# A change to a kernel

A Trainium2 kernel in raw Bass. Each change is traced through the code before it is run; then its result is given, and at the end why.

## The inputs

From the reference program:

~~~python
D_MODEL = 1024
BATCH = 1
SEQ = 512
DEPTH = 1
GRID_W = 64
CTX_LEN = 256
D_MIX = D_MODEL
GLA_WIDTH = D_MIX // 2
GLA_HEADS = 4
GLA_DV = GLA_WIDTH // GLA_HEADS
GLA_DK = GLA_DV // 2
GLA_QK = GLA_HEADS * GLA_DK
GLA_LOWRANK = 16
GLA_TAU = 16.0
GLA_CHUNK = 64
SC_WIDTH = D_MIX - GLA_WIDTH
D_FF = 2816
EPS = 1e-6
COL_K = 0
COL_V = COL_K + GLA_QK
COL_AF = COL_V + GLA_WIDTH
COL_AB = COL_AF + GLA_LOWRANK
COL_Q = COL_AB + GLA_LOWRANK
COL_OG = COL_Q + GLA_QK
COL_SB = COL_OG + GLA_WIDTH
COL_SC = COL_SB + SC_WIDTH
COL_SX = COL_SC + SC_WIDTH
D_IN = COL_SX + SC_WIDTH
POOL_WINDOWS = (2, 4, 8, 16)
N_POOL_GROUPS = len(POOL_WINDOWS)
POOL_WIDTH = D_MODEL
POOL_GROUP = POOL_WIDTH // N_POOL_GROUPS
HEAD_DIM = 64
N_Q_HEADS = D_MODEL // HEAD_DIM
N_KV_HEADS = 2
GQA_GROUP = N_Q_HEADS // N_KV_HEADS
WINDOW = 128
BLOCK = 128
ROPE_DIM = HEAD_DIM // 4
ROPE_THETA = 500000.0
Q_WIDTH = N_Q_HEADS * HEAD_DIM
KV_WIDTH = N_KV_HEADS * HEAD_DIM
CONV_WIDTH = 3
def setup_inputs(seed=0):
    out = dict(first_inputs(seed))
    for name, value in second_inputs(seed + 1).items():
        if name != "x":
            out[name + "_2"] = value
    return out
def setup_inputs(seed=0):
    import zlib
    import numpy as np
    out = dict(_drawn_inputs(seed))
    spreads = {}
    factors = {'b_af': 3.888,
     'b_ab': 5.084,
     'g_head': 3.786,
     'b_sc': 8.0,
     'b_cf': 8.0,
     'attn_norm_2': 2.886,
     'b_gate_2': 3.86,
     'q_norm_2': 8.0,
     'k_norm_2': 8.0,
     'sinks_2': 52.571,
     'conv_b_2': 5.133,
     'ffn_norm_2': 3.351}
    for name, (base, spread) in spreads.items():
        noise = np.random.default_rng([zlib.crc32(name.encode()), seed]).standard_normal(out[name].shape)
        drawn = base * np.exp(spread * noise) if base else spread * noise
        out[name] = jnp.asarray(drawn.astype(out[name].dtype))
    for name, factor in factors.items():
        out[name] = (out[name] * factor).astype(out[name].dtype)
    return out
~~~

## The kernel

This version passes the check below. Parts that the changes do not touch are left out, as marked.

~~~python
import concourse.bass as bass
from concourse import mybir
from contextlib import ExitStack
import numpy as np
F32 = mybir.dt.float32
F32R = mybir.dt.float32r
I32 = mybir.dt.int32
ALU = mybir.AluOpType
ACT = mybir.ActivationFunctionType
AX = mybir.AxisListType
P = 128
D = 1024
T = 512
TC = 256
KT = D // P
EPS = 1e-6
GH, DK, DV = 4, 64, 128
TAU = 16.0
CHUNKS = T // P
# ... lines 20 to 22 left out
GRID = 64
ROWS = T // GRID
QH, HD = 16, 64
KV = 2
NQK = QH + KV
HALF_ROPE = 8
BLOCKS = T // P
POOL_WINDOWS = (2, 4, 8, 16)
COL_K, COL_V, COL_AF, COL_Q, COL_OG = 0, 256, 768, 800, 1056
# ... lines 32 to 34 left out
PAR_ROWS = [("b_ada", 48), ("g_pre_mix", 8), ("g_post_mix", 8), ("g_pre_ffn", 8), ("g_post_ffn", 8),
# ... lines 36 to 40 left out
for _name, _n in PAR_ROWS:
    if _name:
        PAR[_name] = _at
    _at += _n
PAR_TILES = -(-_at // P)
# ... lines 46 to 52 stand in the diff
LEVELS = [64, 32, 16, 8, 4, 2, 1]
def shape_constants():
    c = np.zeros((P, CONST_COLS), np.float32)
    put = lambda name, a: c.__setitem__((slice(None), slice(CONST[name], CONST[name] + a.shape[-1])), a)
    i = np.arange(P)
# ... lines 58 to 64 left out
    band = (k[None, :] <= i[:, None] + P) & (i[:, None] + P - k[None, :] < P)
    put("band", np.where(band, 0.0, -1e30))
    s = np.where(i < DK, 1.0 / TAU, -1.0 / TAU)[:, None]
    put("sign", s)
    put("nsign", -s)
    put("eps", np.full((P, 1), EPS))
# ... lines 71 to 76 stand in the diff
    put("inv_count", np.broadcast_to(n, (P, n.size)))
    return c
def shape_masks():
    i = np.arange(P)
# ... lines 81 to 85 left out
    for _ in range(3):
# ... lines 87 to 90 left out
class Order:
    def __init__(self, engine, semaphore):
        self.engine, self.semaphore, self.count, self.loop = engine, semaphore, 0, None
    def done(self, instruction):
        instruction.then_inc(self.semaphore, 1)
        self.count += 1
# ... lines 97 to 103 left out
def build_program(nc, a, out):
    ctx = ExitStack()
    scope = [ctx]
    def sb(name, shape, dt=F32):
        return scope[-1].enter_context(nc.sbuf_tensor(name, shape, dt))
    held = [0]
    def region(kb, *groups):
        made = {}
        for group in groups:
            with ExitStack() as g:
                used = 0
                for name, shape, dt in group:
                    made[name] = g.enter_context(nc.sbuf_tensor(name, shape, dt))
                    used += int(np.prod(shape[1:])) * (1 if dt == mybir.dt.uint8 else 4)
                assert used <= kb * 1024, (group[0][0], used / 1024)
        held[0] += 1
        sb(f"region_{held[0]}", [P, kb * 256])
        return made
    xT = sb("xT", [P, KT, T])
    cst = sb("cst", [P, CONST_COLS])
    masks = sb("masks", [P, len(LEVELS), P], I32)
    par = sb("par", [P, PAR_TILES * P])
# ... lines 126 to 132 stand in the diff
    dec = sb("dec", [P, GH, ALL_CHUNKS])
    small = sb("small", [P, 96])
    head_eps = sb("head_eps", [P, BLOCKS])
    token_root, token_rinv = sb("token_root", [P, 7, 4]), sb("token_rinv", [P, 7, 4])
    head_root, head_rinv = sb("head_root", [P, CHUNKS, GH]), sb("head_rinv", [P, CHUNKS, GH])
    head_norms = sb("head_norms", [P, 2, HD])
    sinks = sb("sinks", [P, QH])
    positions = sb("positions", [P, BLOCKS], I32)
# ... lines 141 to 143 left out
    H = region(32, [("h_hi", [P, KT, T], F32R), ("h_lo", [P, KT, T], F32R)], [("result", [P, BLOCKS, D], F32)],
               [("mo2", [P, KT, T], F32)])
    h_hi, h_lo, result, mo2 = H["h_hi"], H["h_lo"], H["result"], H["mo2"]
    N = region(14, [("norm_sq", [P, 2, T], F32), ("norm_acc", [P, T], F32), ("norm_root", [P, T], F32),
# ... lines 148 to 152 left out
    M = {}
    with ExitStack() as mix1:
# ... lines 155 to 157 left out
        M |= region(44, [("ada_first", [P, 5, KT, 2 * P], F32)],
                    [("p1", [P, GH, T], F32), ("p2", [P, GH, T], F32), ("G", [P, ALL_CHUNKS, 512], F32),
                     ("SS", [P, CHUNKS, 512], F32), ("ada", [P, 2, 2, 512], F32)],
                    [("yg_hi", [P, 4, T], F32R), ("yg_lo", [P, 4, T], F32R), ("og", [P, GH, T], F32)])
        M |= region(2, [("ada_acc_0", [P, 512], F32)])
        M |= region(24, [("x_tok", [P, ALL_CHUNKS, D], F32)],
# ... lines 164 to 170 stand in the diff
        scope.append(ffn1)
        M |= region(88, [("f_hi", [P, FT, T], F32R), ("f_lo", [P, FT, T], F32R)])
        M |= region(8, [("f_acc", [P, 2, T], F32), ("f_act", [P, 2, T], F32)])
# ... lines 174 to 185 left out
    norm_sq, norm_acc, norm_root, norm_rinv, norm_t, g_e, g_z, g_att, g_qe, ada_acc_1, kd, v2, pt_sb, o_tok = N.values()
    hc_hi, hc_lo, ys_hi, ys_lo, p1, p2, yg_hi, yg_lo = (M[k] for k in (
        "hc_hi", "hc_lo", "ys_hi", "ys_lo", "p1", "p2", "yg_hi", "yg_lo"))
    x_tok, v_tok, B, mo, G, og, SS, ctxT, k_ctx, s_tmp, oT, ada = (M[k] for k in (
# ... lines 190 to 196 stand in the diff
    ps = ctx.enter_context(nc.psum_tensor("ps", [P, 8, 512], F32))
    def const(name, n=1, rows=P):
        return cst[0:rows, CONST[name]:CONST[name] + n]
    def column(name, i=0, n=1):
        return par[:, bass.ds(PAR[name] + i, n)]
# ... lines 202 to 210 stand in the diff
    sems = {}
    def S(name):
        if name not in sems:
            sems[name] = ctx.enter_context(nc.semaphore(name))
        return sems[name]
    def columns(w, first):
        return lambda i: (w[0:D, bass.ds(first + P * i, P)].rearrange("(k p) m -> p k m", p=P), KT)
# ... lines 218 to 228 left out
    w_in, w_in2 = a["w_in"], a["w_in_2"]
# ... lines 230 to 247 left out
    FIRST, at = {}, 0
    for name, n, _, _ in PHASES:
# ... lines 250 to 252 left out
    ADA_PAIRS, FIRST_SLOTS = 8, 5
    ADA_PIECES = 32
    raw_loaded = [S(f"raw_loaded_{s}") for s in range(4)]
    ada_first_loaded = [S(f"ada_first_loaded_{s}") for s in range(FIRST_SLOTS)]
# ... lines 257 to 262 left out
        return range(0, PIECE_SLOTS) if u == 3 else range(min(4 * u - 11, ADA_PIECES), min(4 * u - 7, ADA_PIECES)) if u > 3 else ()
    def load_par_rows(engine, half):
        engine.wait_ge(S("rows_cleared"), 1)
# ... lines 266 to 271 stand in the diff
    TILED = [3]
    ADDS = {0: 7, 1: 7, 2: 6, 4: 6, 5: 7, 6: 7}
    def added(k, n):
# ... lines 275 to 281 left out
    HEAD_PARTS = [slice(0, QH // 2), slice(QH // 2, QH), slice(QH, NQK)]
# ... lines 283 to 306 left out
    def _(sp):
        def load_unit(u, slot, source):
            src, n = source
            if not isinstance(u, int) or u >= 4:
                sp.wait_ge(S("lo_split"), u - 3)
            used = n * src.shape[-1]
            sp.dma_start(raw[:, slot, 0:used].rearrange("p (k m) -> p k m", k=n), src).then_inc(raw_loaded[slot], 16)
        def load_ada(n):
            if n >= PIECE_SLOTS:
                sp.wait_ge(S("ada_added"), 2 * (n - PIECE_SLOTS) + 2)
# ... lines 317 to 332 stand in the diff
                if period == 1:
                    return source(turn * 4 + r)
# ... lines 335 to 345 stand in the diff
                    for r in range(12):
                        load_unit(turn * 12 + (u0 + r), (u0 + r) % 4, source(turn * 4 + r // 3, r % 3))
                continue
# ... lines 349 to 354 left out
        for n, (k0, k1, t0, t1) in enumerate(OUT_GROUPS):
            sp.wait_ge(S("result_copied"), n + 1)
            cols = slice(k0 * P, k1 * P)
            sp.dma_start(out[t0 * P:(t1 + 1) * P, cols].rearrange("(t p) d -> p t d", p=P), result[:, t0:t1 + 1, cols])\
                .then_inc(S("stored"), 16)
        sp.wait_ge(S("stored"), 16 * len(OUT_GROUPS))
    @block.gpsimd
    def _(pool):
        HEAD_COLUMNS = 16
        def split(u, slot, loads):
# ... lines 365 to 368 left out
            pool.tensor_tensor(w_hi[:, slot % 2, 0:HEAD_COLUMNS], few, const("ones", HEAD_COLUMNS), ALU.mult).then_inc(S("hi_split"), 1)
            pool.tensor_scalar(w_hi[:, slot % 2, HEAD_COLUMNS:], raw[:, slot, HEAD_COLUMNS:], 1.0, 0.0, ALU.mult, ALU.add)\
                .then_inc(S("hi_split"), 1)
# ... lines 372 to 378 stand in the diff
                for u in range(first, first + 4):
                    split(turn * 4 + u, u % 4, turn * 16 + 16 * (u // 4 + 1))
            for u in range(first + 4 * turns, end):
                split(u, u % 4, 16 * (u // 4 + 1))
        def residual_odd():
            for m in range(1, KT, 2):
                pool.wait_ge(S("branch_normed"), m + 1)
                pool.tensor_tensor(xT[:, m, :], xT[:, m, :], norm_t[:, 1, :], ALU.add).then_inc(S("x_ready_pool"), 1)
# ... lines 387 to 398 left out
    def _(pe):
# ... lines 400 to 405 left out
        def channels(dst, slot, hi, lo, tiles=range(KT), first=0, last=KT - 1):
            for k in tiles:
                mm = triple(dst, w_hi[:, slot, k * P:(k + 1) * P], w_lo[:, slot, k * P:(k + 1) * P],
                            hi[:, k, :], lo[:, k, :], k == first, k == last)
            return mm
        def tokens(dst, slot, hi, lo, k, k_unit, width, t, first, last):
# ... lines 412 to 420 stand in the diff
                        continue
                    if n == 0:
                        pe.wait_ge(*h_done(i, k))
                    elif k == 0:
                        wait_unit(u + 1)
# ... lines 426 to 436 stand in the diff
            if chunk == 0:
                pe.wait_ge(S("proj_copied"), 8)
            for i in range(4):
                mm = nc.tensor.matmul(ps[:, 1, 4 * chunk + i:4 * chunk + i + 1], ada_acc[chunk % 2][:, i * P:(i + 1) * P],
                                      const("ones"), start=True, stop=True)
            mm.then_inc(S("ada_out"), 1)
# ... lines 443 to 450 stand in the diff
                for t in range(n // P):
                    mm = nc.tensor.matmul(ps[:, stat_bank(k), t:t + 1], norm_sq[:, (KT - 1) % 2, t * P:(t + 1) * P], const("mean"),
                                          start=False, stop=True, skip_group_check=True)
            mm.then_inc(S("norm_ss"), 1)
        def spread(k, n, done):
            pe.wait_ge(S("norm_inverted"), SUMMED.index(k) + 1)
            for t in range(n // P):
                mm = nc.tensor.matmul(ps[:, stat_bank(k), t * P:(t + 1) * P], token_rinv[:, k, t:t + 1].broadcast_to([P, P]),
                                      const("ident", P), start=True, stop=True)
            mm.then_inc(S(done), 1)
        def sum_tiles(k, bank_free):
            pe.wait_ge(*bank_free)
            for m in range(KT):
# ... lines 464 to 509 stand in the diff
                pe.wait_ge(S("gw_loaded"), 64)
            if c >= 2:
                pe.wait_ge(S("gate_min"), c - 1)
            nc.tensor.matmul(ps[:, 4 + c % 2, :], al[:, c * P:(c + 1) * P], gw[:, :], start=True, stop=True)\
# ... lines 514 to 525 left out
        def of_ctx(u, bank):
            for k in range(KT):
                if u == 0:
# ... lines 529 to 536 stand in the diff
        for c in range(3):
            gates(c)
        wait_unit(2)
        channels(ps[:, 0, :], 0, h_hi, h_lo)
# ... lines 541 to 543 left out
        pe.wait_ge(S("mod_ready"), 1)
        pe.wait_ge(S("norm_scaled"), 2 * KT)
        for u in (3, 4):
            wait_unit(u)
            channels(ps[:, 3 + u, :], u % 2, h_hi, h_lo).then_inc(S("units_done"), 1)
# ... lines 549 to 565 left out
        def branch(tile, part):
            n, half = part // 2, part % 2
            u = FIRST["branch"] + 4 * tile + n
            if half == 0:
# ... lines 570 to 574 left out
                elif n == 1:
                    pe.wait_ge(S("mod_ready"), 2)
# ... lines 577 to 607 left out
        def level(c, n):
# ... lines 609 to 611 left out
            pe.wait_ge(S("z_ready"), 2 * step + 2)
            if step >= 1:
# ... lines 614 to 621 stand in the diff
            mm.then_inc(S("level_mm"), 1)
        def diagonal(c):
# ... lines 624 to 629 left out
        def outputs(c):
            pe.wait_ge(S("att_taken"), taken(LV * c + LV - 1))
            pe.wait_ge(S("qe_ready"), 2 * (c + 1))
            pe.wait_ge(S("states_done"), CHUNKS)
            for h in range(GH):
                cols = slice(h * P, (h + 1) * P)
# ... lines 636 to 649 left out
        def out_tile(name, m, hi, lo, ready):
# ... lines 651 to 654 left out
            for k in range(4):
                if m == 0:
                    pe.wait_ge(S("y_ready"), ready + k + 1)
                at = k * 256 + (m % 2) * P
# ... lines 659 to 664 left out
        for c in range(CHUNKS):
            for n in range(LV):
# ... lines 667 to 669 left out
                elif n >= 2:
                    if n == 2:
                        pe.wait_ge(S("branch_act"), 2 * CHUNKS)
                        pe.wait_ge(S("branch_dve"), 3 * CHUNKS)
# ... lines 674 to 687 left out
        pe.wait_ge(S("head_scaled"), CHUNKS)
# ... lines 689 to 694 left out
        sum_tiles(3, (S("rinv_ready"), 3))
        def ffn(i, up, down, modulation, between):
# ... lines 697 to 701 left out
            for r in (2, 3):
# ... lines 703 to 708 left out
                channels(ps[:, r, :], (f + r) % 2, h_hi, h_lo).then_inc(S("units_done"), 1)
# ... lines 710 to 737 left out
        def token_units(name, n_k, width, bank, first_wait, after=lambda i: None):
# ... lines 739 to 771 left out
        def turn_heads(n):
# ... lines 773 to 776 left out
            for r in range(4):
                src = qkv[:, n // 2, (4 * (n % 2) + r) * P:(4 * (n % 2) + r + 1) * P] if n < 8 else \
                    kd[:, r, (n - 8) * P:(n - 7) * P]
                mm = nc.tensor.transpose(ps[:, 2 + n % 2, r * P:(r + 1) * P], src, const("ident", P))
# ... lines 781 to 803 left out
        for i in range(2):
            u = FIRST["wpool"] + i
            wait_unit(u)
            for n in range(4):
# ... lines 808 to 811 left out
                for kk in range(2):
                    at = ((g % 2) * 2 + kk) * 256 + m * P
# ... lines 814 to 818 left out
        def scores(s):
# ... lines 820 to 825 left out
            for i in range(4):
                h = 4 * g + i
                rows = slice((h % 2) * HD, (h % 2) * HD + HD)
                dst = ps[:, 2 + i % 2, (i // 2) * 256 + (0 if n else P):(i // 2) * 256 + 256]
# ... lines 830 to 832 left out
        def turn_probs(s):
# ... lines 834 to 841 left out
            for i in range(4):
                for half in halves(n):
                    at = (i % 2) * 256 + half * P
# ... lines 845 to 848 left out
        def weigh(s):
# ... lines 850 to 853 left out
            for i in range(4):
                h = 4 * g + i
                for half in halves(n):
                    at = (i % 2) * 256 + half * P
# ... lines 858 to 904 left out
                mm = nc.tensor.transpose(ps[:, OUT_BANKS[n], r * P:(r + 1) * P], xT[:, k, t * P:(t + 1) * P], const("ident", P))
# ... lines 906 to 915 left out
    @block.scalar
    def _(act):
# ... lines 918 to 928 stand in the diff
                elif k - 1 in SUMMED:
                    act.wait_ge(S("norm_added"), added(k - 1, ADDS[k - 1]))
# ... lines 931 to 939 stand in the diff
        def load_sqrt(i):
            activate(small[:, 82 + i:83 + i], const("one"), ACT.Sqrt).then_inc(S("sqrt_loaded"), 1)
        def root(k, n=T):
            act.wait_ge(S("norm_ss"), k + 1)
            if k in TILED:
                activate(norm_root[:, :], ps[:, 7, :], ACT.Sqrt, bias=const("eps")).then_inc(S("norm_rooted"), 1)
                return
            activate(token_root[:, k, 0:n // P], ps[:, stat_bank(k), 0:n // P], ACT.Sqrt, bias=const("eps")).then_inc(S("norm_rooted"), 1)
        def shifted(i, m, dst, shift, n=T):
            act.wait_ge(S("norm_scaled"), KT * i + m + 1)
            activate(dst[:, m, :], normed(m)[:, 0:n], ACT.Identity, bias=shift(m)).then_inc(S("h_hi_ready"), 1)
# ... lines 951 to 985 stand in the diff
        def copy_k(j):
            act.wait_ge(S("units_done"), FIRST["k"] + j + 1)
            bank = 2 - 2 * j
            for i in range(2):
                activate(p2[0:DK, 2 * j + i, :], ps[i * DK:(i + 1) * DK, bank, :], ACT.Copy).then_inc(S("proj_copied"), 1)
                activate(k_ctx[0:DK, 2 * j + i, :], ps[i * DK:(i + 1) * DK, bank + 1, 0:TC], ACT.Copy).then_inc(S("proj_copied"), 1)
# ... lines 992 to 995 left out
        activate(al[0:32, 0:T], ps[0:32, 0, :], ACT.Copy).then_inc(S("low_copied"), 1)
        activate(al[0:32, T:T + TC], ps[0:32, 1, 0:TC], ACT.Copy).then_inc(S("low_copied"), 1)
# ... lines 998 to 1004 left out
        for f, kw in ((ACT.Exp, {"scale": -1.0}), (ACT.Ln, {"bias": const("one")})):
# ... lines 1006 to 1011 left out
            order.wait()
# ... lines 1013 to 1026 left out
        for c in range(ALL_CHUNKS):
            activate(v_tok[:, c, :], ps[:, 2 + c, :], ACT.Copy).then_inc(S("v_copied"), 1)
        for n in range(ALL_CHUNKS):
# ... lines 1030 to 1038 left out
            activate((g_qe, g_att)[n % 2][:, :], ps[:, 4 + 3 * (n % 2), :], ACT.Copy).then_inc(S("ket_copied"), 1)
        def exp_level(step):
# ... lines 1041 to 1044 left out
            activate(e[:, :, 1, :], e[:, :, 1, :], ACT.Exp, scale=const("sign")).then_inc(S("e_ready"), 1)
            activate(e[:, :, 0, :], e[:, :, 0, :], ACT.Exp, scale=const("nsign")).then_inc(S("e_ready"), 1)
# ... lines 1047 to 1053 left out
        def branch_in(i):
# ... lines 1055 to 1062 left out
            activate(c_sc[:, :], ps[:, 2, :], ACT.Copy).then_inc(S("branch_act"), 1)
# ... lines 1064 to 1069 left out
        def branch_hi(i):
            act.wait_ge(S("branch_dve"), 3 * i + 3)
            activate(ys_hi[:, i, :], c_acc[:, :], ACT.Copy).then_inc(S("y_hi_ready"), 1)
# ... lines 1073 to 1165 left out
        def head_squares(i):
            cols = HEAD_PARTS[i]
            cols = slice(cols.start * HD, cols.stop * HD)
# ... lines 1169 to 1177 left out
        for n, (name, cols) in enumerate((("q2a", slice(0, 512)), ("q2b", slice(512, 1024)))):
# ... lines 1179 to 1200 left out
        def turned(n):
            act.wait_ge(S("q_turned"), n + 1)
            if n < 8:
                activate(qT[:, 4 * (n % 2):4 * (n % 2) + 4, (n // 2) * P:(n // 2 + 1) * P],
                         ps[:, 2 + n % 2, :].rearrange("p (k t) -> p k t", k=4), ACT.Copy).then_inc(S("qT_copied"), 1)
            else:
                activate(kT[:, n - 8, :], ps[:, 2 + n % 2, :], ACT.Copy).then_inc(S("qT_copied"), 1)
# ... lines 1208 to 1243 left out
        def copy_probs(s):
# ... lines 1245 to 1247 left out
            for i in range(2):
                act.wait_ge(S("probs_turned"), 2 * s + i + 1)
                v = lambda t: t.rearrange("p (h c t) -> p h c t", h=2, c=2)[:, :, (0 if n else 1):, :]
                activate(v(pt_sb[:, i, :]), v(ps[:, 4 + i, :]), ACT.Copy).then_inc(S("pt_copied"), 1)
# ... lines 1252 to 1266 left out
        for k in range(KT):
# ... lines 1268 to 1271 left out
            activate(y2_hi[:, k, :], qT[:, k, :], ACT.Copy).then_inc(S("y2_hi_ready"), 1)
        load_sqrt(1)
        for m in range(KT):
            act.wait_ge(*x_done(2, m))
            activate(h_hi[:, m, :], xT[:, m, :], ACT.Copy, scale=column("ffn_norm_2", m)).then_inc(S("h_hi_ready"), 1)
            square(6, m, lambda m: xT[:, m, :], lambda m: act.wait_ge(*x_done(2, m)))
# ... lines 1278 to 1280 left out
        for n, (k0, k1, t0, t1) in enumerate(OUT_GROUPS):
            act.wait_ge(S("result_turned"), n + 1)
            used = (k1 - k0) * (t1 + 1 - t0) * P
            activate(result[:, t0:t1 + 1, k0 * P:k1 * P], ps[:, OUT_BANKS[n], 0:used].rearrange("p (t d) -> p t d", t=t1 + 1 - t0),
                     ACT.Copy).then_inc(S("result_copied"), 1)
    @block.vector
# ... lines 1287 to 1307 stand in the diff
        def add_square(k, m, n):
# ... lines 1309 to 1316 stand in the diff
                vec.reciprocal(norm_rinv[:, :], norm_root[:, :]).then_inc(S("rinv_ready"), 1)
                return
            vec.reciprocal(token_rinv[:, k, 0:n // P], token_root[:, k, 0:n // P]).then_inc(S("norm_inverted"), 1)
        def scaled(i, m, src, scale, n, rinv):
            if m >= 4:
                dve.wait_ge(*h_done(i, m - 4))
            elif i == 1:
                dve.wait_ge(*h_done(0, m + 4))
            vec.scalar_tensor_tensor(normed(m)[:, 0:n], src(m), scale(m), rinv, ALU.mult, ALU.mult)\
                .then_inc(S("norm_scaled"), 1)
        def low_part(i, m, hi, lo, shift, n=T):
            if i >= 2 and m % 2:
                return
            dve.wait_ge(S("h_hi_ready"), KT * i + m + 1)
            vec.scalar_tensor_tensor(lo[:, m, :], normed(m)[:, 0:n], shift(m), hi[:, m, :].bitcast(F32),
                                     ALU.add, ALU.subtract).then_inc(S("h_ready"), 1)
        def modulated(k, i, src, scale, shift, hi, lo, n=T):
            dve.wait_ge(S("rinv_ready"), k + 1)
            rinv = norm_rinv[:, :] if k in TILED else ps[:, stat_bank(k), 0:n]
            for m in range(KT):
                scaled(i, m, src, scale, n, rinv)
                if m >= 1:
# ... lines 1339 to 1350 stand in the diff
            if i == 0:
# ... lines 1352 to 1358 stand in the diff
            dve.wait_ge(ada_loaded[n % PIECE_SLOTS], 16 * (n // PIECE_SLOTS + 1))
            chunk = n // 4
            acc = ada_acc[chunk % 2][:, :]
# ... lines 1362 to 1372 left out
        def late_modulation():
            dve.wait_ge(S("ada_out"), 8)
            order.done(vec.tensor_tensor(mod[:, 16:48, 0], ps[:, 1, 0:32], column("b_ada", 16, 32), ALU.add))
            order.wait()
            order.done(vec.tensor_tensor(gate_out[:, 0, :], mod[:, 16:24, 0], column("g_post_mix", 0, KT), ALU.mult))
            order.done(vec.tensor_tensor(gate_out[:, 1, :], mod[:, 40:48, 0], column("g_post_ffn", 0, KT), ALU.mult))
            vec.scalar_tensor_tensor(scale_in[:, 2, :], mod[:, 32:40, 0], 1.0, column("g_pre_ffn", 0, KT), ALU.add, ALU.mult)\
                .then_inc(S("mod_ready"), 1)
# ... lines 1381 to 1385 left out
        vec.tensor_copy(p1[DK:P, :, :], p2[0:DK, :, :]).then_inc(S("p_copied"), 1)
        vec.tensor_copy(k_ctx[DK:P, :, :], k_ctx[0:DK, :, :]).then_inc(S("p_copied"), 1)
# ... lines 1388 to 1395 left out
        vec.tensor_copy(p2[DK:P, :, :], p1[0:DK, :, :]).then_inc(S("p_copied"), 1)
# ... lines 1397 to 1402 left out
        order.wait()
        dve.wait_ge(S("p_copied"), 3)
        def ke_offset(n, c):
            if n >= 2:
                dve.wait_ge(S("ke_ready"), n - 1)
            vec.tensor_tensor(g_e[:, n % 2, :].rearrange("p (h t) -> p h t", h=GH), Bc[:, :, c, :],
                              dec[:, :, c:c + 1].broadcast_to([P, GH, P]), ALU.subtract).then_inc(S("ke_offset"), 1)
# ... lines 1410 to 1458 left out
        def take(step):
# ... lines 1460 to 1466 left out
            for bank, side in ((4, 1), (5, 0)):
                dst = flat(g_att[:, :], n)[:, :, :, side, :]
                src = ps[:, bank, 0:256].rearrange("p (h b t) -> p h b t", h=GH, t=half)
# ... lines 1470 to 1491 left out
        def branch_taps(i):
            dve.wait_ge(S("conv_center"), i + 1)
            acc, p = (t[:, :].rearrange("p (r c) -> p r c", c=GRID) for t in (c_acc, c_p))
# ... lines 1495 to 1520 left out
        def advance(rows, dst, src, c):
            for h in range(GH):
                cols = slice(h * P, (h + 1) * P)
# ... lines 1524 to 1566 left out
        def gated_residual(k, r, gate, mo_tile, hs):
# ... lines 1568 to 1571 left out
            for m in range(KT + 1):
                if m < KT:
                    if m >= 2:
                        dve.wait_ge(*x_done(r, m - 2))
                    src = mo_tile if m == 0 else ps[:, m - 1, :]
# ... lines 1577 to 1588 left out
        def ffn_pair(i, up, j, s, n):
            acc = f_acc[:, s, :]
# ... lines 1591 to 1595 left out
            if i == 0:
# ... lines 1597 to 1599 left out
                for dr, dc in taps:
                    cut = lambda d, n: (slice(max(0, 1 - d), n - max(0, d - 1)), slice(max(0, d - 1), n - max(0, 1 - d)))
# ... lines 1602 to 1656 left out
        turned = 2 * HALF_ROPE
# ... lines 1658 to 1754 left out
        def maxima(s):
# ... lines 1756 to 1761 left out
            for i in range(4):
                h = 4 * g + i
                at = (i // 2) * 256
# ... lines 1765 to 1864 left out
~~~

## The check

Each version is built for the chip and then run in the instruction-level simulator with its race detector on. The run must end, and the outputs must be finite and agree with the reference within bounds. A version can fail by a data race, a semaphore race, a deadlock, NaN or inf, wrong values, a read of memory that it has not written, or a refusal by the build. The simulator fills memory that was never written with NaN and refuses most reads of bytes that still belong to an earlier tile. The race detector takes semaphore waits and drains, with what follows from them, as order. Queue order serves between TensorE's matmuls and transposes, except in the row-tile case below; on another engine it does not order a compute instruction's write after an earlier compute instruction's read, whatever the distance. It also counts as data races, when nothing orders them, two engines on one PSUM bank and 32-partition quadrant, reads included; two matmuls from different row tiles of one tiling mode into one bank and quadrant; and two Pool instructions in which different Q7 cores both read or both write the same 16 partitions, the cores being counted from each operand's start partition. A wait on an engine's compute instruction covers its earlier compute instructions. Most reads of SBUF or PSUM bytes last written under another tensor's name are refused, padding included.

## Change 1, to the kernel above

~~~diff
--- before.py
+++ after.py
@@ -46,7 +46,7 @@
 CONST = {}
 CONST_COLS = 0
 for _name, _n in [("ident", P), ("upto", P), ("from", P), ("ones", 16), ("mean", 1), ("head_mean", 1),
-                  ("band", 2 * P), ("sign", 1), ("nsign", 1), ("eps", 1), ("eps4", 1), ("one", 1), ("zero", 1), ("half_pi", 1), ("inv_freq", HALF_ROPE),
+                  ("band", 2 * P), ("sign", 1), ("nsign", 1), ("eps", 1), ("eps4", 1), ("one", 1), ("zero", 1), ("half_pi", 1), ("pick", 2), ("inv_freq", HALF_ROPE),
                   ("inv_count", 16 * len(POOL_WINDOWS))]:
     CONST[_name] = CONST_COLS
     CONST_COLS += _n
@@ -71,6 +71,7 @@
     put("eps4", np.full((P, 1), 4 * EPS))
     put("one", np.ones((P, 1)))
     put("half_pi", np.full((P, 1), np.pi / 2))
+    put("pick", (i[:, None] % 32 == np.arange(2)[None, :]) * 1.0)
     f = np.float32(500000.0) ** (-np.arange(0, 2 * HALF_ROPE, 2, dtype=np.float32) / np.float32(2 * HALF_ROPE))
     put("inv_freq", np.broadcast_to(f, (P, HALF_ROPE)))
     n = np.stack([1.0 / np.minimum(np.arange(16) + 1.0, w) for w in POOL_WINDOWS]).reshape(1, -1)
@@ -126,7 +127,7 @@
     raw = sb("raw", [P, 4, 1024])
     w_hi = sb("w_hi", [P, 2, 1024], F32R)
     w_lo = sb("w_lo", [P, 2, 1024], F32R)
-    cond = sb("cond", [P, KT, 2])
+    cond = sb("cond", [P, KT, 32])
     mod = sb("mod", [P, 48, 2])
     scale_in = sb("scale_in", [P, 3, KT])
     gate_out = sb("gate_out", [P, 2, KT])
@@ -164,7 +165,7 @@
                     [("v_tok", [P, ALL_CHUNKS, 512], F32), ("B", [P, GH, T + TC], F32)],
                     [("mo", [P, KT, T], F32)])
         M |= region(8, [("ctxT", [P, KT, TC], F32)], [("k_ctx", [P, GH, TC], F32), ("s_tmp", [P, 512], F32)], [("oT", [P, GH, T], F32)])
-        M |= region(6, [("par_rows", [P, PAR_TILES, P], F32)], [("al", [33, T + TC], F32), ("gw", [33, 512], F32)],
+        M |= region(6, [("par_rows", [P, PAR_TILES, P], F32), ("cond_rows", [P, P], F32)], [("al", [33, T + TC], F32), ("gw", [33, 512], F32)],
                     [("c_sc", [P, T], F32), ("c_p", [P, T], F32), ("c_acc", [P, T], F32)])
         scope.pop()
     with ExitStack() as ffn1:
@@ -190,7 +191,7 @@
         "x_tok", "v_tok", "B", "mo", "G", "og", "SS", "ctxT", "k_ctx", "s_tmp", "oT", "ada"))
     ada_first = M["ada_first"]
     ada_acc = (M["ada_acc_0"], ada_acc_1)
-    par_rows, al, gw, c_sc, c_p, c_acc = (M[k] for k in ("par_rows", "al", "gw", "c_sc", "c_p", "c_acc"))
+    par_rows, cond_rows, al, gw, c_sc, c_p, c_acc = (M[k] for k in ("par_rows", "cond_rows", "al", "gw", "c_sc", "c_p", "c_acc"))
     f_hi, f_lo, f_acc, f_act = (M[k] for k in ("f_hi", "f_lo", "f_acc", "f_act"))
     pl_hi, pl_lo, y2_hi, y2_lo, ya, qkv, rinv_2, ga, squares2, qT, kT, pw, rot, scores_sb = (M[k] for k in (
         "pl_hi", "pl_lo", "y2_hi", "y2_lo", "ya", "qkv", "rinv_2", "ga", "squares2", "qT", "kT", "pw", "rot", "scores_sb"))
@@ -202,9 +203,12 @@
     LV = len(LEVELS)
     def taken(step):
         return 2 * step + 2 + (step + 1) // LV
+    TURN_BANKS = [0, 1, 6, 7]
+    PAIR_ORDER = [4, 5, 6, 7, 0, 1, 2, 3]
+    PAIR_BANKS = {4: 2, 5: 2, 6: 4, 7: 4, 0: 5, 1: 5, 2: 4, 3: 4}
     STATE_ORDER = [CHUNKS, CHUNKS + 1, 0, 1, 2, 3]
     row = lambda name: a[name].rearrange("(r p) -> r p", p=P)
-    PAR_LOADS = [(n, 0, c, row(n)) for n, c in PAR_ROWS if n and n[:-2] not in ("w_cf", "conv_w_2")]
+    PAR_LOADS = [(n, 0, c, row(n)) for n, c in PAR_ROWS if n and n[:-2] not in ("w_cf", "conv_w_2") and n not in ("c", "c_ctx")]
     PAR_LOADS += [("w_cf_a", 0, 110, row("w_cf")[0:110, :]), ("w_cf_b", 0, 88, row("w_cf")[110:198, :]),
                   ("conv_w_2_a", 0, 88, row("conv_w_2")[0:88, :]), ("conv_w_2_b", 0, 44, row("conv_w_2")[88:132, :])]
     PAR_DMAS = len(PAR_LOADS)
@@ -266,6 +270,8 @@
         for name, first, n, src in PAR_LOADS[half::2]:
             r = PAR[name] + first
             engine.dma_start(par_rows[r % P:r % P + n, r // P, :], src).then_inc(S("par_loaded"), 16)
+    def squares_of(k):
+        return (norm_root, norm_rinv[:, 0:2 * TC].rearrange("p (i t) -> p i t", i=2)) if k == 1 else (norm_acc, norm_sq)
     def stat_bank(k):
         return {1: 6, 5: 0}.get(k, 7)
     SUMMED = [0, 1, 2, 4, 5, 6]
@@ -317,16 +323,22 @@
             chunk, k = n // 4, 2 * (n % 4)
             sp.dma_start(ada_slot(n), a["w_ada"][k * P:(k + 2) * P, 2048 + 512 * chunk:2560 + 512 * chunk]
                          .rearrange("(k p) m -> p k m", p=P)).then_inc(ada_loaded[n % PIECE_SLOTS], 16)
+        for i, name in enumerate(("c", "c_ctx")):
+            sp.dma_start(cond_rows[KT * i:KT * (i + 1), :], row(name)).then_inc(S("cond_loaded"), 16)
         for i in range(2):
             sp.dma_start(x_tok[:, 0:CHUNKS, 512 * i:512 * i + 512],
                          a["x"][:, 512 * i:512 * i + 512].rearrange("(t p) d -> p t d", p=P)).then_inc(S(f"x_loaded_{i}"), 16)
         sp.dma_start(x_tok[:, CHUNKS:, :], a["ctx"].rearrange("(t p) d -> p t d", p=P)).then_inc(S("ctx_loaded"), 16)
         load_par_rows(sp, 1)
-        for n in range(ADA_PAIRS):
-            if n >= FIRST_SLOTS:
-                sp.wait_ge(S("ada_first_used"), n - FIRST_SLOTS + 1)
-            sp.dma_start(ada_first[:, n % FIRST_SLOTS, :, :], a["w_ada"][:, n * 2 * P:(n + 1) * 2 * P]
-                         .rearrange("(k p) m -> p k m", p=P)).then_inc(ada_first_loaded[n % FIRST_SLOTS], 16)
+        for i, n in enumerate(PAIR_ORDER):
+            if i >= FIRST_SLOTS:
+                sp.wait_ge(S("ada_first_used"), i - FIRST_SLOTS + 1)
+            sp.dma_start(ada_first[:, i % FIRST_SLOTS, :, :], a["w_ada"][:, n * 2 * P:(n + 1) * 2 * P]
+                         .rearrange("(k p) m -> p k m", p=P)).then_inc(ada_first_loaded[i % FIRST_SLOTS], 16)
+            if i == 3:
+                load_unit(0, 0, columns(w_in, COL_AF)(0))
+            elif i == 5:
+                load_unit(1, 1, columns(w_in, COL_K)(0))
         for name, n, period, source in PHASES:
             u0 = FIRST[name]
             def cut(turn, r):
@@ -335,11 +347,19 @@
                 return source[r % period](turn * (4 // period) + r // period)
             if u0 + n <= FIRST["out_s"]:
                 for i in range(n):
-                    load_unit(u0 + i, (u0 + i) % 4, cut(i // 4, i % 4))
+                    if u0 + i >= 2:
+                        load_unit(u0 + i, (u0 + i) % 4, cut(i // 4, i % 4))
                     if u0 + i == 3:
-                        sp.wait_ge(S("ada_turned"), 1)
+                        sp.wait_ge(S("ada_turned"), 5)
                     for n_piece in pieces_after(u0 + i):
                         load_ada(n_piece)
+                    if u0 + i == 4:
+                        sp.dma_start(masks[:, :, :], a["masks"]).then_inc(S("masks_loaded"), 16)
+                        sp.dma_start(head_norms[:, 0, :], a["q_norm_2"].partition_broadcast(P)).then_inc(S("heads_loaded"), 16)
+                        sp.dma_start(head_norms[:, 1, :], a["k_norm_2"].partition_broadcast(P)).then_inc(S("heads_loaded"), 16)
+                        sp.dma_start(sinks[:, :], a["sinks_2"].partition_broadcast(P)).then_inc(S("heads_loaded"), 16)
+                        with nc.allow_non_contiguous_dma(reason="512 positions, tokens on partitions"):
+                            sp.dma_start(positions[:, :], a["positions_2"].rearrange("(t p) -> p t", p=P)).then_inc(S("heads_loaded"), 16)
                 continue
             if n == DOWN_UNITS:
                 with sp.Fori(0, DOWN_UNITS // 12) as turn:
@@ -372,7 +392,7 @@
             pool.wait_ge(S("hi_split"), u * 2 + 2)
             pool.tensor_tensor(w_lo[:, slot % 2, :], raw[:, slot, :], w_hi[:, slot % 2, :].bitcast(F32),
                                ALU.subtract).then_inc(S("lo_split"), 1)
-        pool.wait_ge(S("consts_loaded"), 16)
+        pool.wait_ge(S("consts_loaded"), 32)
         def stream(first, end):
             turns = (end - first) // 4
             with pool.Fori(0, turns) as turn:
@@ -412,9 +432,10 @@
             return triple(dst, hi[:, k, t * P:(t + 1) * P], lo[:, k, t * P:(t + 1) * P],
                           w_hi[:, slot, k_unit * width:(k_unit + 1) * width],
                           w_lo[:, slot, k_unit * width:(k_unit + 1) * width], first, last)
-        def two_units(u, i, banks):
+        def two_units(u, i, banks, before=lambda at: None):
             wait_unit(u)
             for at in range(KT + 4):
+                before(at)
                 for n in range(2):
                     k = at - 4 * n
                     if at >= 8 and n == 0 or k < 0 or k >= KT:
@@ -426,11 +447,13 @@
                     mm = channels(ps[:, banks[n], :], (u + n) % 2, h_hi, h_lo, [k])
                     if k == KT - 1:
                         yield mm
-        def ada_pair(n):
-            pe.wait_ge(ada_first_loaded[n % FIRST_SLOTS], 16 * (n // FIRST_SLOTS + 1))
+        def ada_pair(i):
+            n = PAIR_ORDER[i]
+            pe.wait_ge(ada_first_loaded[i % FIRST_SLOTS], 16 * (i // FIRST_SLOTS + 1))
             for t in range(KT):
-                mm = nc.tensor.matmul(ps[0:2, 2 + n // 2, (n % 2) * 256:(n % 2) * 256 + 256], cond[:, t, :],
-                                      ada_first[:, n % FIRST_SLOTS, t, :], start=(t == 0), stop=(t == KT - 1))
+                j = t % 4
+                mm = nc.tensor.matmul(ps[32 * j:32 * j + 32, PAIR_BANKS[n], (n % 2) * 256:(n % 2) * 256 + 256], cond[:, t, :],
+                                      ada_first[:, i % FIRST_SLOTS, t, :], start=(t < 4), stop=(t >= 4), skip_group_check=True)
             mm.then_inc(S("ada_first_used"), 1)
         def ada_sum(chunk):
             pe.wait_ge(S("ada_added"), 8 * chunk + 8)
@@ -443,8 +466,9 @@
         def sum_squares(k, n):
             pe.wait_ge(S("norm_added"), added(k, ADDS[k]))
             whole = ADDS[k] == KT - 1
+            acc = squares_of(k)[0]
             for t in range(n // P):
-                mm = nc.tensor.matmul(ps[:, stat_bank(k), t:t + 1], norm_acc[:, t * P:(t + 1) * P], const("mean"),
+                mm = nc.tensor.matmul(ps[:, stat_bank(k), t:t + 1], acc[:, t * P:(t + 1) * P], const("mean"),
                                       start=(t == 0), stop=whole, skip_group_check=True)
             if not whole:
                 pe.wait_ge(S("norm_squared"), KT * k + KT)
@@ -464,46 +488,63 @@
                 pe.wait_ge(S("norm_squared"), KT * k + m + 1)
                 nc.tensor.matmul(ps[:, 7, :], const("mean").broadcast_to([P, P]), norm_sq[:, m % 2, :], start=(m == 0), stop=(m == KT - 1))\
                     .then_inc(S("norm_ss" if m == KT - 1 else "square_used"), 1)
-        pe.wait_ge(S("consts_loaded"), 16)
-        for n in range(14):
-            if n in (0, 4):
-                pe.wait_ge(S(f"x_loaded_{n // 4}"), 16)
-            elif n == 8:
-                pe.wait_ge(S("par_loaded"), PAR_DMAS * 16)
-            elif n == 10:
-                pe.wait_ge(S("ctx_loaded"), 16)
-            if n >= 6:
-                pe.wait_ge(S("turned_out"), n - 5)
-            for r in range(4):
-                if n < 8:
-                    src = x_tok[:, r, n * P:(n + 1) * P]
-                elif n < 10:
-                    if r == 3:
-                        continue
-                    src = par_rows[:, 3 * (n - 8) + r, :]
-                else:
-                    k = 2 * (n - 10) + r // 2
-                    src = x_tok[:, CHUNKS + r % 2, k * P:(k + 1) * P]
-                mm = nc.tensor.transpose(ps[:, n % 6, r * P:(r + 1) * P], src, const("ident", P))
-            mm.then_inc(S("turned"), 1)
+        def turn_inputs(ns):
+            for n in ns:
+                if n in (0, 4):
+                    pe.wait_ge(S(f"x_loaded_{n // 4}"), 16)
+                elif n == 8:
+                    pe.wait_ge(S("ctx_loaded"), 16)
+                elif n == 12:
+                    pe.wait_ge(S("par_loaded"), PAR_DMAS * 16)
+                if n >= 12:
+                    pe.wait_ge(S("ctx_turned"), n - 11)
+                elif n >= 4:
+                    pe.wait_ge(S("turned_out"), n - 3)
+                for r in range(4):
+                    if n < 8:
+                        src = x_tok[:, r, n * P:(n + 1) * P]
+                    elif n >= 12:
+                        if r == 3:
+                            continue
+                        src = par_rows[:, 3 * (n - 12) + r, :]
+                    else:
+                        k = 2 * (n - 8) + r // 2
+                        src = x_tok[:, CHUNKS + r % 2, k * P:(k + 1) * P]
+                    mm = nc.tensor.transpose(ps[:, TURN_BANKS[n % 4], r * P:(r + 1) * P], src, const("ident", P))
+                mm.then_inc(S("turned"), 1)
+        def turn_row(i):
+            pe.wait_ge(S("ada_rows"), i + 1)
+            tiles = range(8 + 4 * i, 12 + 4 * i) if i < 2 else range(2 * (i - 2), 2 * (i - 2) + 2)
+            for r, m in enumerate(tiles):
+                mm = nc.tensor.matmul(ps[:, 3, 2 * m:2 * m + 2], v_tok[:, i, r * P:(r + 1) * P], const("pick", 2), start=True, stop=True)
+            if i >= 1:
+                mm.then_inc(S("ada_turned"), 1)
+        pe.wait_ge(S("consts_loaded"), 32)
+        pe.wait_ge(S("cond_loaded"), 32)
+        nc.tensor.transpose(ps[:, 5, 0:2 * KT], cond_rows[0:2 * KT, :], cst[0:2 * KT, CONST["ident"]:CONST["ident"] + 2 * KT])\
+            .then_inc(S("cond_turned"), 1)
+        turn_inputs(range(12))
         pe.wait_ge(S("cond_ready"), 2)
-        pe.wait_ge(S("turned_out"), 14)
-        for n in range(ADA_PAIRS):
-            ada_pair(n)
-            if n == 3:
-                sum_squares(0, T)
-            elif n == 4:
-                spread(0, T, "rinv_ready")
-            elif n == 5:
-                sum_squares(1, TC)
-            elif n == 6:
-                spread(1, TC, "rinv_ready")
-        for m in range(16):
-            if m % 4 == 0:
-                pe.wait_ge(S("ada_rows"), m // 4 + 1)
-            mm = nc.tensor.matmul(ps[:, 2, 2 * m:2 * m + 2], v_tok[0:2, m // 4, (m % 4) * P:(m % 4 + 1) * P],
-                                  cst[0:2, CONST["ident"]:CONST["ident"] + 2], start=True, stop=True)
-        mm.then_inc(S("ada_turned"), 1)
+        ada_pair(0)
+        ada_pair(1)
+        turn_inputs(range(12, 14))
+        pe.wait_ge(S("ctx_turned"), 4)
+        sum_squares(0, T)
+        turn_row(0)
+        ada_pair(2)
+        spread(0, T, "rinv_ready")
+        ada_pair(3)
+        sum_squares(1, TC)
+        turn_row(1)
+        spread(1, TC, "rinv_ready")
+        ada_pair(4)
+        turn_row(2)
+        ada_pair(5)
+        turn_row(3)
+        def late_pairs(at):
+            if at in (2, 4):
+                ada_pair(5 + at // 2)
+                turn_row(3 + at // 2)
         def gates(c):
             if c == 0:
                 pe.wait_ge(S("low_copied"), 2)
@@ -529,8 +570,8 @@
                     pe.wait_ge(*h_done(1, k))
                 mm = channels(ps[:, bank, 0:TC], u % 2, hc_hi, hc_lo, [k])
             mm.then_inc(S("units_done"), 1)
-        pe.wait_ge(S("turned_out"), 14)
-        for _ in two_units(0, 0, (0, 2)):
+        pe.wait_ge(S("turned_out"), 10)
+        for _ in two_units(0, 0, (0, 2), late_pairs):
             pass
         of_ctx(0, 1)
         of_ctx(1, 3)
@@ -614,8 +655,8 @@
                 pe.wait_ge(S("att_taken"), taken(step - 1))
             else:
                 pe.wait_ge(S("state_read"), ALL_CHUNKS)
-            for bank, at, half_at in ((4, 0, 1), (5, DK, 0)):
-                for h in range(GH):
+            for h in range(GH):
+                for bank, at, half_at in ((4, 0, 1), (5, DK, 0)):
                     zh = z[at:at + DK, h, :]
                     rhs = zh.rearrange("p (b s t) -> p b s t", s=2, t=half)[:, :, half_at, :]
                     mm = nc.tensor.matmul(ps[:, bank, h * 64:(h + 1) * 64], zh, rhs, start=True, stop=True)
@@ -918,11 +959,12 @@
         order = Order(act, S("scalar_order"))
         def activate(*args, **kw):
             return nc.scalar.activation(*args, **kw)
-        act.dma_start(cst[:, :], a["consts"]).then_inc(S("consts_loaded"), 16)
-        load_par_rows(act, 0)
+        act.dma_start(cst[:, 0:P], a["consts"][:, 0:P]).then_inc(S("consts_loaded"), 16)
+        act.dma_start(cst[:, P:], a["consts"][:, P:]).then_inc(S("consts_loaded"), 16)
         def square(k, m, src, wait, n=T):
             wait(m)
-            dst = norm_sq[:, m % 2, 0:n]
+            acc, buffers = squares_of(k)
+            dst = buffers[:, m % 2, 0:n]
             if k in TILED:
                 if m >= 2:
                     act.wait_ge(S("square_used"), 7 * TILED.index(k) + m - 1)
@@ -931,9 +973,9 @@
                 else:
                     act.wait_ge(S("norm_ss"), k)
             elif m == 0:
-                if k >= 1:
+                if k >= 2:
                     act.wait_ge(S("norm_ss"), k)
-                dst = norm_acc[:, 0:n]
+                dst = acc[:, 0:n]
             elif m >= 3:
                 act.wait_ge(S("norm_added"), added(k, m - 2))
             activate(dst, src(m), ACT.Square).then_inc(S("norm_squared"), 1)
@@ -951,35 +993,36 @@
             if i == 2 and m % 2:
                 act.wait_ge(S("h_hi_ready"), KT * i + m + 1)
                 activate(normed(m), normed(m), ACT.Identity, bias=shift(m)).then_inc(S("shifted"), 1)
-        x_square = lambda m: square(0, m, lambda m: xT[:, m, :], lambda m: act.wait_ge(S("turned_out"), m + 1))
-        for m in range(3):
-            x_square(m)
-        act.wait_ge(S("turned_out"), 10)
-        activate(cond[:, :, 0], column("c", 0, KT), ACT.Silu).then_inc(S("cond_ready"), 1)
-        activate(cond[:, :, 1], column("c_ctx", 0, KT), ACT.Silu).then_inc(S("cond_ready"), 1)
-        for m in range(3, KT):
-            x_square(m)
+        act.wait_ge(S("cond_cleared"), 1)
+        act.wait_ge(S("cond_turned"), 1)
+        for i in range(2):
+            activate(cond[:, :, i], ps[:, 5, KT * i:KT * (i + 1)], ACT.Silu).then_inc(S("cond_ready"), 1)
+        load_par_rows(act, 0)
+        def copy_row(i):
+            act.wait_ge(S("ada_first_used"), 2 * i + 2 if i < 2 else i + 3)
+            bank, cols = ((2, slice(0, 512)), (4, slice(0, 512)), (5, slice(0, 256)), (5, slice(256, 512)),
+                          (4, slice(0, 256)), (4, slice(256, 512)))[i]
+            activate(v_tok[:, i, 0:cols.stop - cols.start], ps[:, bank, cols], ACT.Copy).then_inc(S("ada_rows"), 1)
         for m in range(KT):
-            square(1, m, lambda m: ctxT[:, m, :], lambda m: act.wait_ge(S("turned_out"), 10 + m // 2 + 1), TC)
-            if m == 2:
-                root(0)
+            square(0, m, lambda m: xT[:, m, :], lambda m: act.wait_ge(S("turned_out"), m + 1))
+        for i in range(4):
+            act.wait_ge(S("turned"), 9 + i)
+            activate(ctxT[:, 2 * i:2 * i + 2, :].rearrange("p k t -> p (k t)"), ps[:, TURN_BANKS[i], :], ACT.Copy).then_inc(S("ctx_turned"), 1)
+        for m in range(KT):
+            square(1, m, lambda m: ctxT[:, m, :], lambda m: act.wait_ge(S("ctx_turned"), m // 2 + 1), TC)
+        root(0)
+        copy_row(0)
+        copy_row(1)
         root(1, TC)
-        for i in range(4):
-            act.wait_ge(S("ada_first_used"), 2 * i + 2)
-            activate(v_tok[0:2, i, :], ps[0:2, 2 + i, :], ACT.Copy).then_inc(S("ada_rows"), 1)
         act.wait_ge(S("gw_cleared"), 2)
         gwv = gw[:, :].rearrange("r (h d e) -> r h d e", h=GH, d=2)
         for d, (w, b) in enumerate((("w_af", "b_af"), ("w_ab", "b_ab"))):
             act.dma_start(gwv[16 * d:16 * d + 16, :, d, :], a[w].rearrange("r (h e) -> r h e", h=GH)).then_inc(S("gw_loaded"), 16)
             act.dma_start(gwv[32:33, :, d, :], a[b].rearrange("(r h e) -> r h e", r=1, h=GH)).then_inc(S("gw_loaded"), 16)
-        act.dma_start(masks[:, :, :], a["masks"]).then_inc(S("masks_loaded"), 16)
-        act.dma_start(head_norms[:, 0, :], a["q_norm_2"].partition_broadcast(P)).then_inc(S("heads_loaded"), 16)
-        act.dma_start(head_norms[:, 1, :], a["k_norm_2"].partition_broadcast(P)).then_inc(S("heads_loaded"), 16)
-        act.dma_start(sinks[:, :], a["sinks_2"].partition_broadcast(P)).then_inc(S("heads_loaded"), 16)
-        with nc.allow_non_contiguous_dma(reason="512 positions, tokens on partitions"):
-            act.dma_start(positions[:, :], a["positions_2"].rearrange("(t p) -> p t", p=P)).then_inc(S("heads_loaded"), 16)
-        act.wait_ge(S("mod_ready"), 1)
         for m in range(KT):
+            if m % 2 == 0:
+                copy_row(2 + m // 2)
+                act.wait_ge(S("shift_ready"), m // 2 + 1)
             shifted(0, m, h_hi, lambda m: mod[:, m, 0:1])
         for m in range(KT):
             shifted(1, m, hc_hi, lambda m: mod[:, m, 1:2], TC)
@@ -1287,21 +1330,20 @@
     def _(dve):
         order = Order(dve, S("vector_order"))
         vec = nc.vector
+        vec.memset(cond[:, :, :], 0.0).then_inc(S("cond_cleared"), 1)
         vec.memset(par_rows[:, :, :], 0.0).then_inc(S("rows_cleared"), 1)
         vec.memset(small[:, 80:81], 0.0).then_inc(S("f_hi_ready"), 2)
         vec.memset(small[:, 81:82], 0.0).then_inc(S("f_ready"), 2)
-        for n in range(14):
+        def turned_out(n):
             dve.wait_ge(S("turned"), n + 1)
+            bank = TURN_BANKS[n % 4]
             if n < 8:
-                dst, src = xT[:, n, :], ps[:, n % 6, :]
-            elif n < 10:
-                dst, src = par[:, 3 * (n - 8) * P:3 * (n - 7) * P], ps[:, n % 6, 0:3 * P]
+                dst, src = xT[:, n, :], ps[:, bank, :]
             else:
-                dst, src = ctxT[:, 2 * (n - 10):2 * (n - 10) + 2, :].rearrange("p k t -> p (k t)"), ps[:, n % 6, :]
+                dst, src = par[:, 3 * (n - 12) * P:3 * (n - 11) * P], ps[:, bank, 0:3 * P]
             vec.tensor_copy(dst, src).then_inc(S("turned_out"), 1)
-            if n == 9:
-                vec.memset(gw[:, :], 0.0).then_inc(S("gw_cleared"), 1)
-                vec.memset(al[32:33, :], 1.0).then_inc(S("gw_cleared"), 1)
+        for n in range(8):
+            turned_out(n)
         def add_squares(k, n=T):
             for m in range(1, ADDS[k] + 1):
                 add_square(k, m, n)
@@ -1309,8 +1351,8 @@
             dve.wait_ge(S("norm_squared"), KT * k + m + 1)
             if m >= 2:
                 dve.wait_ge(S("norm_added"), added(k, m - 1))
-            vec.tensor_tensor(norm_acc[:, 0:n], norm_acc[:, 0:n], norm_sq[:, m % 2, 0:n], ALU.add)\
-                .then_inc(S("norm_added"), 1)
+            acc, buffers = squares_of(k)
+            vec.tensor_tensor(acc[:, 0:n], acc[:, 0:n], buffers[:, m % 2, 0:n], ALU.add).then_inc(S("norm_added"), 1)
         def invert(k, n=T):
             dve.wait_ge(S("norm_rooted"), k + 1)
             if k in TILED:
@@ -1339,12 +1381,19 @@
                     low_part(i, m - 1, hi, lo, shift, n)
             low_part(i, KT - 1, hi, lo, shift, n)
         add_squares(0)
+        for n in range(12, 14):
+            turned_out(n)
+        vec.memset(gw[:, :], 0.0).then_inc(S("gw_cleared"), 1)
+        vec.memset(al[32:33, :], 1.0).then_inc(S("gw_cleared"), 1)
+        add_squares(1, TC)
         invert(0)
-        add_squares(1, TC)
         invert(1, TC)
+        def add_bias(tiles):
+            return vec.tensor_tensor(mod[:, tiles, :], ps[:, 3, 2 * tiles.start:2 * tiles.stop].rearrange("p (m i) -> p m i", i=2),
+                                     column("b_ada", tiles.start, tiles.stop - tiles.start).unsqueeze(2)
+                                     .broadcast_to([P, tiles.stop - tiles.start, 2]), ALU.add)
         dve.wait_ge(S("ada_turned"), 1)
-        order.done(vec.tensor_tensor(mod[:, 0:16, :], ps[:, 2, 0:32].rearrange("p (m i) -> p m i", i=2),
-                                     column("b_ada", 0, 16).unsqueeze(2).broadcast_to([P, 16, 2]), ALU.add))
+        order.done(add_bias(slice(8, 16)))
         order.wait()
         for i in range(2):
             ins = vec.scalar_tensor_tensor(scale_in[:, i, :], mod[:, 8:16, i], 1.0, column("g_pre_mix", 0, KT), ALU.add, ALU.mult)
@@ -1352,7 +1401,17 @@
                 order.done(ins)
         ins.then_inc(S("mod_ready"), 1)
         dve.wait_ge(S("mod_ready"), 1)
-        modulated(0, 0, lambda m: xT[:, m, :], lambda m: scale_in[:, 0, m:m + 1], lambda m: mod[:, m, 0:1], h_hi, h_lo)
+        dve.wait_ge(S("rinv_ready"), 1)
+        x_scaled = lambda m: scaled(0, m, lambda m: xT[:, m, :], lambda m: scale_in[:, 0, m:m + 1], T, ps[:, stat_bank(0), :])
+        for m in range(4):
+            x_scaled(m)
+        for m in range(KT):
+            if m % 2 == 0:
+                dve.wait_ge(S("ada_turned"), m // 2 + 2)
+                add_bias(slice(m, m + 2)).then_inc(S("shift_ready"), 1)
+            low_part(0, m, h_hi, h_lo, lambda m: mod[:, m, 0:1])
+            if m < 4:
+                x_scaled(m + 4)
         modulated(1, 1, lambda m: ctxT[:, m, :], lambda m: scale_in[:, 1, m:m + 1], lambda m: mod[:, m, 1:2], hc_hi, hc_lo, TC)
         gate_min = B[:, :, :].rearrange("p h t -> p (h t)").rearrange("p (c n) -> p c n", c=ALL_CHUNKS)
         def ada_piece(n):
~~~

### Trace

**Step 1. The hunks in order.**
- Constants: a new `pick` of 2 columns, with ones where partition % 32 equals the column.
- `cond` widens to `[P, KT, 32]`. `cond_rows [P, P]` joins the region of `par_rows`.
- `TURN_BANKS`, `PAIR_ORDER` and `PAIR_BANKS` are new, and c and c_ctx leave `PAR_LOADS`.
- `squares_of(1)` uses `norm_root` and `norm_rinv`.
- SP: loads `cond_rows`, orders the pairs by `PAIR_ORDER`, loads units 0 and 1 early, waits `ada_turned` 5, and takes over the masks and heads loads.
- Pool: `consts_loaded` 32.
- PE: `two_units` gets `before`, `ada_pair` uses four column tiles, `sum_squares` uses `acc`, and there are `turn_inputs`, `turn_row` and interleaved `late_pairs`. The two loops of `level` swap.
- ACT: split consts DMA, Silu from PSUM, ctx copies, `copy_row`. The wait on `mod_ready` goes and waits on `shift_ready` come.
- DVE: memset of `cond`, `turned_out`, `add_bias` in five pieces, and an open-coded first modulation.

**Step 2. Is `cond` whole before PE reads it?** DVE clears all 32 columns with `cond_cleared`. ACT waits for that and for `cond_turned`, then writes columns 0 and 1. PE runs `pe.wait_ge(S("cond_ready"), 2)` before `ada_pair(0)`. The source is bank 5, columns 0:16, transposed from 16 loaded rows after `cond_loaded` 32. Both DMAs share that semaphore, but the wait is for their full total. Bank 5 is next written at `ada_pair(4)`, after `cond_ready`. The region holds 3072 + 512 bytes with six tiles, far below 6 KiB.

**Step 3. Does the four-way accumulation give the right sum?** For t = 0..3 the output is partitions 32t..32t+31 with `start`, and t = 4..7 adds to the same quadrants. The Trainium skill's PSUM page says that `first_mm` clears bits over the bank within the quadrants written, and not data. Pair 5's starts in bank 2 therefore leave pair 4's finished columns 0:256 intact. All contractions use 128 rows, so there is one row tile. `turn_row` multiplies by `pick`, which adds partitions j, 32+j, 64+j and 96+j. All 128 partitions of `v_tok` are written by `copy_row`, at width 512 for i < 2 and 256 after that. The reads stay in those widths (4 tiles, then 2).

**Step 4. Indices of pairs and rows.** Pairs 4,5 go to bank 2, tiles 8..11, `copy_row(0)` at `ada_first_used` 2. Pairs 6,7 go to bank 4, tiles 12..15, at 4. Pair 0 goes to bank 5, columns 0:256, at 5. Pair 1 takes columns 256:512 at 6. Pairs 2 and 3 take bank 4 at 7 and 8. These agree with `turn_row`'s tiles. `ada_pair(5)` writes bank 5 after `turn_row(2)` waited `ada_rows` 3, so ACT's read of row 2 is done. `ada_pair(7)` likewise follows `ada_rows` 5, and bank 4's reuse by `ada_pair(6)` follows `ada_rows` 2.

**Step 5. Transposes and their banks.** n = 4..11 wait `turned_out` n-3, that is 1..8, and n = 12, 13 wait `ctx_turned` 1 and 2. Banks 6 and 7 take statistics only after `ctx_turned` 4. Bank 0 goes to `two_units` and bank 1 to `of_ctx`, after `turned_out` 10, and DVE produces 8 + 2 = 10. `v_tok` overlies `x_tok`, but `copy_row(0)` follows pairs that PE issues after all `x_tok` transposes, and a wait covers earlier work.

**Step 6. Can the new interleaving deadlock?** PE waits `ada_rows` 1 in `turn_row(0)`; ACT reaches `copy_row(0)` after `root(0)`, which needs `norm_ss` 1, issued just before. `spread(1)` needs `root(1)`, which follows `copy_row(1)`, which needs pair index 3, already issued. `turn_row(4)` needs `copy_row(4)`, hence `shift_ready` 2 and the first four scaled tiles, all independent of PE's remaining work. SP waits `ada_turned` 5, and `turn_row` increments for i = 1..5. Units 0 and 1 are loaded before that wait. No cycle appears.

**Step 7. Squares of ctx.** With k = 1, m = 0 writes `norm_root`, m = 1 and 2 write the two halves of `norm_rinv`, and m = 3 waits `norm_added`. These buffers have no earlier use in the printed lines, and the k = 0 buffers remain separate. The removed `norm_ss` wait at k = 1 is thus not needed.

**Step 8. Is bank 3 safe between PE's writes and DVE's reads?** Every `turn_row` writes `ps[:, 3, 2m:2m+2]` on all 128 partitions, and every `add_bias` reads `ps[:, 3, ...]`. The check counts different columns of one bank as a conflict, so each read must be ordered before the following write.
- `add_bias(slice(0, 2))` against `turn_row(3)`: the latter waits `ada_rows` 4. ACT's `copy_row(3)` comes after its wait for `shift_ready` 1. Ordered.
- `add_bias(slice(2, 4))` against `turn_row(4)`: `copy_row(4)` follows `shift_ready` 2. Ordered, and row 5 follows `shift_ready` 3 the same way.
- `add_bias(slice(8, 16))` against `turn_row(2)`: DVE starts this read after `dve.wait_ge(S("ada_turned"), 1)`, and it ends with `vector_order` and later `mod_ready`. PE's path to `turn_row(2)` is `turn_row(1)`, `spread(1, ...)`, `ada_pair(4)`, then `ada_rows` 3.

**Step 9. Following each wait on that last path.** `spread(1)` waits `norm_inverted` 2, raised by `invert(1)`, which DVE issues before the `add_bias`, so it says nothing about the read. `ada_pair(4)` waits slot 4's first load, which SP issues at i = 4 with no `ada_first_used` wait. `ada_rows` 3 comes from `copy_row(2)`, which waits `ada_first_used` 5; ACT's preceding waits are `norm_ss` 2 and `gw_cleared` 2, both raised without that read. In ACT's loop, `copy_row(2 + m // 2)` stands ahead of `act.wait_ge(S("shift_ready"), m // 2 + 1)`, so at m = 0 no later DVE signal has been seen. The removed `act.wait_ge(S("mod_ready"), 1)` stood before this loop and has no replacement ahead of `copy_row(2)`. PE's write of bank 3, columns 0..3, and DVE's read of columns 16..31 are unordered, on every quadrant.

**Step 10. Remaining places.** `of_ctx(1, 3)` writes bank 3 after `h_done(1, k)` waits, which lie behind all `add_bias` reads. Swapping the loops in `level` keeps the two row halves in banks 4 and 5 respectively, so different row tiles never share a bank. Late pairs release bank 4 before `gates(0)` through `ada_rows` 6.

**Step 11. Weighing.** Values, counts and reuse of SBUF trace correctly. The one gap is bank 3: `turn_row(2)` against the first `add_bias`. A matmul usually arrives later, after eight matmuls of `ada_pair(4)`, but a detector that takes only waits and drains, with what follows from them, as order between two engines would report it. The forecast is a data race on a PSUM bank.

Verdict before the run: it fails with a data race (chance of passing: 12 in 100).

### Result

The version failed with a data race.

~~~text
PsumBankConflict: PSUM bank conflict (core 0): PE WRITE(ps) and the earlier DVE READ(ps) both use PSUM bank 3, partitions 0-31, and nothing orders them: the earlier instruction is DVE instruction #33 and engine PE is only synchronized with DVE instructions through #32.
Prior Instruction I-7235 : DVE TensorTensor wait:S[ada_turned]>=1 out=[dt.float32@mod_set+16:[[96, 128], [1, 16]]] in=[dt.float32@ps_set+1552:[[4096, 128], [1, 16]], dt.float32@par_set+8:[[768, 128], [1, 8], [0, 2]]] op=AluOpType.add  update:S[vector_order]++1
Current Instruction I-1044 :  PE Matmult wait:S[ada_rows]>=3 out=[dt.float32@ps_set+1536:[[4096, 128], [1, 2]]] in=[dt.float32@cst_set+665:[[739, 128], [1, 2]], dt.float32@v_tok_set+1024:[[3072, 128], [1, 128]]] start_tensor_calc=True stop_tensor_calc=True tile_size=(128, 128) tile_position=(0, 0) 
~~~

## Trying a fix

Steps 8 and 9 found it: DVE instruction #33 is `add_bias(slice(8, 16))`, offset 1552 (bank 3, column 16), and the PE Matmult at offset 1536 is the first of `turn_row(2)`, holding only `ada_rows` 3. PE must itself wait for `mod_ready` 1.

~~~diff
--- before.py
+++ after.py
@@ -539,4 +539,5 @@
         spread(1, TC, "rinv_ready")
         ada_pair(4)
+        pe.wait_ge(S("mod_ready"), 1)
         turn_row(2)
         ada_pair(5)
~~~

`mod_ready` 1 is raised by a DVE instruction after the bank 3 read, so the wait covers it. It needs only `ada_turned` 1 and both `invert` calls, whose PE inputs are issued before `ada_pair(4)`, so no cycle arises. The later increment of `mod_ready` follows the counted one. Later bank 3 reads are ordered through `shift_ready`. The remaining risk is a second fault hidden behind this one, likely in lines left out. Chance of passing: 82 in 100.

The patched version passed the check.

The run confirms that `pe.wait_ge(S("mod_ready"), 1)` ahead of `turn_row(2)` orders the bank 3 write after the DVE read and brings no deadlock in the simulator; the patched version was not run on a chip. The patch cures the fault and keeps the whole change. It gives up the overlap of `turn_row(2)` with DVE's two `scale_in` computations, which follow the read. PE need not hold that wait itself: by the printed lines, a wait of ACT for `mod_ready` 1 ahead of `copy_row(2)` would order the write too, through `ada_rows` 3; that form was not run.

## Why change 1 failed

The deciding rule, from the check and the Trainium skill's PSUM page, goes by bank and quadrant, so disjoint columns do not help. Before the change, all sixteen tiles were written ahead of the single `ada_turned`, so no row write followed the read.

A chip would be exposed too: by that page an overlap raises `PSUM_COLLISION` and can return wrong read data. Whether these two overlap in time is not run.

The trace in hindsight. Steps 8 and 9 decided it, and both hold: step 8 set the first `add_bias` against `turn_row(2)`, and step 9 ruled out the orderings on PE's path. Step 8's closing of rows 3 to 5 also holds, since `copy_row(3)` to `copy_row(5)` each come after ACT's wait for `shift_ready` 1 to 3. The patched version's pass bears out step 6 on deadlock for this order of pairs and rows, and step 3's four-tile accumulation gives values within the bounds in the simulator. Step 7's closing on earlier uses rested on printed lines only.

To carry over. When one batch of matmuls into a PSUM bank is split so that another engine reads between the parts, check that each later write is ordered, directly or through another engine's waits, after the preceding read of that bank and quadrant, whatever the columns, and that a removed wait had not been carrying that order.
